# RMS scale of both MLPs moved from the up-projection outputs to the down-projection read-out

A Trainium2 kernel in raw Bass, reviewed for correctness before it was run.

## The reference

~~~python
import math
import jax, jax.numpy as jnp
from jax import lax
import numpy as np
D_MODEL = 2048
BATCH = 1
SEQ = 256
DEPTH = 2
CHUNK = 64
EPS = 1e-6
D_MIX = D_MODEL
D_LRU = D_MIX // 2
LRU_BLOCKS = 16
LRU_BLOCK = D_LRU // LRU_BLOCKS
CONV_WIDTH = 4
LRU_C = 8.0
HEAD_DIM = 64
N_Q_HEADS = (D_MIX - D_LRU) // HEAD_DIM
N_KV_HEADS = 2
Q_PER_KV = N_Q_HEADS // N_KV_HEADS
Q_DIM = N_Q_HEADS * HEAD_DIM
KV_DIM = N_KV_HEADS * HEAD_DIM
IN_COLS = 2 * D_LRU + Q_DIM + 2 * KV_DIM
WINDOW = 128
WINDOW_CHUNKS = WINDOW // CHUNK
S5_GROUP = 16
S5_GROUPS = D_MODEL // S5_GROUP
S5_STATE = 64
D_FF = 4 * D_MODEL
N_EVEN = (DEPTH + 1) // 2
N_ODD = DEPTH // 2
NEG_INF = -1e30
kernel_name = "hybrid_rglru_swa_sink_s5_trunk"
def rmsnorm(x, g):
    xf = x.astype(jnp.float32)
    y = xf * lax.rsqrt(jnp.mean(xf * xf, axis=-1, keepdims=True) + EPS) * g.astype(jnp.float32)
    return y.astype(x.dtype)
def _linear_combine(c1, c2):
    a1, b1 = c1
    a2, b2 = c2
    return a1 * a2, a2 * b1 + b2
def causal_depthwise_conv(x, w, b):
    L = x.shape[1]
    xp = jnp.pad(x, ((0, 0), (CONV_WIDTH - 1, 0), (0, 0)))
    y = b + xp[:, 0:L] * w[0]
    for k in range(1, CONV_WIDTH):
        y = y + xp[:, k:k + L] * w[k]
    return y
def rg_lru(x, w_a, b_a, w_x, b_x, lam):
    B_, L, _ = x.shape
    xf = x.astype(jnp.float32)
    xb = xf.reshape(B_, L, LRU_BLOCKS, LRU_BLOCK)
    r = jax.nn.sigmoid(jnp.einsum('blhi,hij->blhj', xb, w_a.astype(jnp.float32)).reshape(B_, L, D_LRU)
                       + b_a.astype(jnp.float32))
    i = jax.nn.sigmoid(jnp.einsum('blhi,hij->blhj', xb, w_x.astype(jnp.float32)).reshape(B_, L, D_LRU)
                       + b_x.astype(jnp.float32))
    log_a = -LRU_C * r * jax.nn.softplus(-lam.astype(jnp.float32))
    a = jnp.exp(log_a)
    u = jnp.sqrt(-jnp.expm1(2.0 * log_a)) * (i * xf)
    _, h = lax.associative_scan(_linear_combine, (a, u), axis=1)
    return h
def swa_sink_attention(q, k, v, q_gain, k_gain, sinks):
    B_, L = q.shape[:2]
    n_chunks = L // CHUNK
    q = rmsnorm(q.astype(jnp.float32), q_gain)
    k = rmsnorm(k.astype(jnp.float32), k_gain)
    v = v.astype(jnp.float32)
    qc = q.reshape(B_, n_chunks, CHUNK, N_KV_HEADS, Q_PER_KV, HEAD_DIM)
    def band(t):
        t = t.reshape(B_, n_chunks, CHUNK, N_KV_HEADS, HEAD_DIM)
        tp = jnp.pad(t, ((0, 0), (WINDOW_CHUNKS - 1, 0), (0, 0), (0, 0), (0, 0)))
        return jnp.concatenate([tp[:, s:s + n_chunks] for s in range(WINDOW_CHUNKS)], axis=2)
    kb, vb = band(k), band(v)
    chunk_idx = jnp.arange(n_chunks)[:, None]
    key_slot = jnp.arange(WINDOW_CHUNKS * CHUNK)[None, :] // CHUNK
    valid = chunk_idx >= (WINDOW_CHUNKS - 1 - key_slot)
    scores = jnp.einsum('bnqkgd,bnjkd->bnkgqj', qc, kb) * (HEAD_DIM ** -0.5)
    scores = jnp.where(valid[None, :, None, None, None, :], scores, NEG_INF)
    sink = sinks.astype(jnp.float32).reshape(N_KV_HEADS, Q_PER_KV)[None, None, :, :, None, None]
    m = jnp.maximum(jnp.max(scores, axis=-1, keepdims=True), sink)
    p = jnp.exp(scores - m)
    denom = jnp.sum(p, axis=-1, keepdims=True) + jnp.exp(sink - m)
    o = jnp.einsum('bnkgqj,bnjkd->bnqkgd', p / denom, vb)
    return o.reshape(B_, L, Q_DIM)
def s5_grouped(u, lam_re, lam_im, log_step, b_re, b_im, c_re, c_im, d_skip):
    B_, L, _ = u.shape
    uf = u.astype(jnp.float32).reshape(B_, L, S5_GROUPS, S5_GROUP)
    lam = lax.complex(lam_re.astype(jnp.float32), lam_im.astype(jnp.float32))
    step = jnp.exp(log_step.astype(jnp.float32))[:, None]
    lam_bar = jnp.exp(lam * step)
    b = lax.complex(b_re.astype(jnp.float32), b_im.astype(jnp.float32))
    b_bar = ((lam_bar - 1.0) / lam)[:, :, None] * b
    bu = jnp.einsum('blgh,gph->blgp', uf.astype(jnp.complex64), b_bar)
    a = jnp.broadcast_to(lam_bar, bu.shape)
    _, h = lax.associative_scan(_linear_combine, (a, bu), axis=1)
    c = lax.complex(c_re.astype(jnp.float32), c_im.astype(jnp.float32))
    y = jnp.real(jnp.einsum('blgp,ghp->blgh', h, c)) \
        + d_skip.astype(jnp.float32).reshape(S5_GROUPS, S5_GROUP) * uf
    return y.reshape(B_, L, D_MODEL)
def setup_inputs(seed: int = 0) -> dict:
    key = jax.random.key(seed)
    ks = jax.random.split(key, 32)
    f32 = jnp.float32
    nrm = lambda k, shape, s: jax.random.normal(k, shape, f32) * s
    x = jax.random.normal(ks[0], (BATCH, SEQ, D_MODEL), f32)
    mix_norm_e = 1.0 + nrm(ks[1], (N_EVEN, D_MODEL), 0.02)
    w_in_e = nrm(ks[2], (N_EVEN, D_MODEL, IN_COLS), D_MODEL ** -0.5)
    conv_w = nrm(ks[3], (N_EVEN, CONV_WIDTH, D_LRU), CONV_WIDTH ** -0.5)
    conv_b = nrm(ks[4], (N_EVEN, D_LRU), 0.01)
    lru_wa = nrm(ks[5], (N_EVEN, LRU_BLOCKS, LRU_BLOCK, LRU_BLOCK), LRU_BLOCK ** -0.5)
    lru_ba = nrm(ks[6], (N_EVEN, D_LRU), 0.01)
    lru_wx = nrm(ks[7], (N_EVEN, LRU_BLOCKS, LRU_BLOCK, LRU_BLOCK), LRU_BLOCK ** -0.5)
    lru_bx = nrm(ks[8], (N_EVEN, D_LRU), 0.01)
    a_pow = jax.random.uniform(ks[9], (N_EVEN, D_LRU), f32, 0.9, 0.999)
    s = a_pow ** (1.0 / LRU_C)
    lru_lambda = jnp.log(s) - jnp.log1p(-s)
    q_gain = 1.0 + nrm(ks[10], (N_EVEN, HEAD_DIM), 0.02)
    k_gain = 1.0 + nrm(ks[11], (N_EVEN, HEAD_DIM), 0.02)
    sinks = nrm(ks[12], (N_EVEN, N_Q_HEADS), 0.5)
    w_out_e = nrm(ks[13], (N_EVEN, D_MIX, D_MODEL), D_MIX ** -0.5)
    mix_norm_o = 1.0 + nrm(ks[14], (N_ODD, D_MODEL), 0.02)
    n_idx = jnp.broadcast_to(jnp.arange(S5_STATE, dtype=f32), (N_ODD, S5_GROUPS, S5_STATE))
    s5_lam_re = -0.5 + nrm(ks[15], (N_ODD, S5_GROUPS, S5_STATE), 0.01)
    s5_lam_im = jnp.pi * n_idx + nrm(ks[16], (N_ODD, S5_GROUPS, S5_STATE), 0.01)
    s5_log_step = jax.random.uniform(ks[17], (N_ODD, S5_GROUPS), f32, math.log(1e-3), math.log(1e-1))
    s5_b_re = nrm(ks[18], (N_ODD, S5_GROUPS, S5_STATE, S5_GROUP), (2 * S5_GROUP) ** -0.5)
    s5_b_im = nrm(ks[19], (N_ODD, S5_GROUPS, S5_STATE, S5_GROUP), (2 * S5_GROUP) ** -0.5)
    s5_c_re = nrm(ks[20], (N_ODD, S5_GROUPS, S5_GROUP, S5_STATE), 0.5)
    s5_c_im = nrm(ks[21], (N_ODD, S5_GROUPS, S5_GROUP, S5_STATE), 0.5)
    s5_d = nrm(ks[22], (N_ODD, D_MODEL), 1.0)
    w_glu = nrm(ks[23], (N_ODD, D_MODEL, 2 * D_MODEL), D_MODEL ** -0.5)
    ffn_norm = 1.0 + nrm(ks[24], (DEPTH, D_MODEL), 0.02)
    w_up = nrm(ks[25], (DEPTH, D_MODEL, D_FF), D_MODEL ** -0.5)
    w_down = nrm(ks[26], (DEPTH, D_FF, D_MODEL), D_FF ** -0.5)
    return {"x": x, "mix_norm_e": mix_norm_e, "w_in_e": w_in_e, "conv_w": conv_w, "conv_b": conv_b,
            "lru_wa": lru_wa, "lru_ba": lru_ba, "lru_wx": lru_wx, "lru_bx": lru_bx,
            "lru_lambda": lru_lambda, "q_gain": q_gain, "k_gain": k_gain, "sinks": sinks,
            "w_out_e": w_out_e, "mix_norm_o": mix_norm_o, "s5_lam_re": s5_lam_re,
            "s5_lam_im": s5_lam_im, "s5_log_step": s5_log_step, "s5_b_re": s5_b_re,
            "s5_b_im": s5_b_im, "s5_c_re": s5_c_re, "s5_c_im": s5_c_im, "s5_d": s5_d,
            "w_glu": w_glu, "ffn_norm": ffn_norm, "w_up": w_up, "w_down": w_down}
def reference(x, mix_norm_e, w_in_e, conv_w, conv_b, lru_wa, lru_ba, lru_wx, lru_bx, lru_lambda,
              q_gain, k_gain, sinks, w_out_e, mix_norm_o, s5_lam_re, s5_lam_im, s5_log_step,
              s5_b_re, s5_b_im, s5_c_re, s5_c_im, s5_d, w_glu, ffn_norm, w_up, w_down):
    B_, L, _ = x.shape
    split_at = [D_LRU, 2 * D_LRU, 2 * D_LRU + Q_DIM, 2 * D_LRU + Q_DIM + KV_DIM]
    for layer in range(DEPTH):
        j = layer // 2
        if layer % 2 == 0:
            h = rmsnorm(x, mix_norm_e[j])
            proj = h @ w_in_e[j]
            x_br, gate_br, q, k, v = jnp.split(proj, split_at, axis=-1)
            x_br = causal_depthwise_conv(x_br, conv_w[j], conv_b[j])
            y_lru = rg_lru(x_br, lru_wa[j], lru_ba[j], lru_wx[j], lru_bx[j], lru_lambda[j]) \
                * jax.nn.gelu(gate_br.astype(jnp.float32))
            y_att = swa_sink_attention(q.reshape(B_, L, N_Q_HEADS, HEAD_DIM),
                                       k.reshape(B_, L, N_KV_HEADS, HEAD_DIM),
                                       v.reshape(B_, L, N_KV_HEADS, HEAD_DIM),
                                       q_gain[j], k_gain[j], sinks[j])
            mixed = jnp.concatenate([y_lru, y_att], axis=-1).astype(x.dtype)
            x = x + mixed @ w_out_e[j]
        else:
            h = rmsnorm(x, mix_norm_o[j])
            y = s5_grouped(h, s5_lam_re[j], s5_lam_im[j], s5_log_step[j], s5_b_re[j], s5_b_im[j],
                           s5_c_re[j], s5_c_im[j], s5_d[j])
            g = jax.nn.gelu(y).astype(x.dtype) @ w_glu[j]
            val, gate = jnp.split(g, 2, axis=-1)
            x = x + val * jax.nn.sigmoid(gate)
        h = rmsnorm(x, ffn_norm[layer])
        x = x + jnp.square(jax.nn.relu(h @ w_up[layer])) @ w_down[layer]
    return x
_drawn_inputs = setup_inputs
def setup_inputs(seed=0):
    import zlib
    import numpy as np
    out = dict(_drawn_inputs(seed))
    spreads = {}
    factors = {'mix_norm_e': 6.058,
     'conv_b': 8.342,
     'lru_ba': 48.781,
     'lru_bx': 46.082,
     'q_gain': 8.0,
     'k_gain': 8.0,
     'sinks': 8.0,
     'mix_norm_o': 184.435,
     's5_lam_re': 200.0,
     'ffn_norm': 8.0}
    for name, (base, spread) in spreads.items():
        noise = np.random.default_rng([zlib.crc32(name.encode()), seed]).standard_normal(out[name].shape)
        drawn = base * np.exp(spread * noise) if base else spread * noise
        out[name] = __import__('jax').numpy.asarray(drawn.astype(out[name].dtype))
    for name, factor in factors.items():
        out[name] = (out[name] * factor).astype(out[name].dtype)
    return out
~~~

## The kernel before

This version passed the check below.

Parts that the change does not touch are left out, as marked.

~~~python
from contextlib import ExitStack, contextmanager
import math
import concourse.bass as bass
from concourse import mybir
F32 = mybir.dt.float32
F32R = mybir.dt.float32r
ACT = mybir.ActivationFunctionType
ALU = mybir.AluOpType
AX = mybir.AxisListType
P = 128
D = 2048
L = 256
KC = D // P
EPS = 1e-6
DL = D // 2
LC = DL // P
NKV = 2
NH = 2 * LC + NKV
HD = 64
CH = 64
NCH = L // CH
QKV0 = 2 * DL
LRU_C = 8.0
FF = 4 * D
QTR = FF // D
UK = 4
NU = KC // UK
TW = 2 * P
NT = 64
TPC = 4
SH = 16
CT = 4
NC4 = L // CT
NSLOT = 6
S_IN, S_OUT, S_DIR, S_COS, S_SIN, S_ALL = 0, 512, 1024, 1280, 1536, 2048
TWO_PI_INV = 1.0 / (2.0 * math.pi)
MAGIC = 1.5 * 2.0 ** 23
PI_HI = 6.28125
PI_MID = 0.0019350051879882812
PI_LO = 2.0 * math.pi - PI_HI - PI_MID
PI_CLAMP = 3.1415925
NP2 = 32 + NH
V_ALONE = 13
INPUTS_AHEAD = 3
P_Q = 0
P_KV = P_Q + 4
P_XB = P_KV + 1
P_GT = P_XB + 4
P_OUT = P_GT + 4
P_MLP0 = P_OUT + 8
P_GLU = P_MLP0 + 16 * QTR
# ... lines 52 to 54 left out
SLOT_SUM, SLOT_WIDE, SLOT_Q = 1, 4, 5
# ... lines 56 to 58 left out
N_PCOL = 120
C_BA, C_BX, C_LAM, C_QG, C_KG = 0, 8, 16, 24, 25
N_PCOL2 = 26
N_PAR = 20
class Tally:
# ... lines 64 to 68 left out
    def skip(self, n):
        self.count += n
        self.seen += n
    def inc(self, ins):
        ins.then_inc(self.sem, 1)
        self.skip(1)
    def wait(self, eng, n=1):
        self.skip(n)
        eng.wait_ge(self.sem, self.value)
    def again(self, eng):
        eng.wait_ge(self.sem, self.value)
@contextmanager
def trips(eng, n, *per_trip):
    entry = [t.value for t, _ in per_trip]
    seen = [t.seen for t, _ in per_trip]
# ... lines 84 to 91 left out
def trunk_kernel(nc, x, mix_norm_e, w_in_e, conv_w, conv_b, lru_wa, lru_ba, lru_wx, lru_bx, lru_lambda,
# ... lines 93 to 96 left out
    with ctx:
        def sb(name, shape, dt=F32, on=ctx):
            return on.enter_context(nc.sbuf_tensor(name, shape, dt))
        def sem(name):
            return ctx.enter_context(nc.semaphore(name))
        par_d = nc.dram_tensor("s5_params", (KC, P, S_ALL), F32, kind="Internal").ap()
        u_d = nc.dram_tensor("s5_u", (KC, P, L), F32, kind="Internal").ap()
        y_d = nc.dram_tensor("s5_y_d", (KC, P, L), F32, kind="Internal").ap()
# ... lines 105 to 158 left out
        with ExitStack() as o:
            slot_over_sums = sb("slot_over_sums", [P, S_ALL], on=o)
        cross = sb("cross", [P, 2, 2, L])
        sq = sb("sq", [P, 2, L])
        ss = sb("ss", [P, 2, L])
        rs = sb("rs", [P, L])
        nv = sb("nv", [P, L])
        nw = sb("nw", [P, L])
        xsq = sb("xsq", [P, 2])
        xss = sb("xss", [P, 4, 2])
        with ExitStack() as o:
            cti = sb("cti", [P, 2, TPC, HD + 2 * SH], on=o)
            turn8 = sb("turn8", [P, 2, NT, 8], on=o)
        slot_last = sb("slot_last", [P, S_ALL])
        ident = sb("ident", [P, P])
        ones = sb("ones", [P, P])
        pcol = sb("pcol", [P, N_PCOL])
        pcol2 = sb("pcol2", [P, N_PCOL2])
        lcol = sb("lcol", [P, 2, NT])
# ... lines 178 to 189 left out
        ps = ctx.enter_context(nc.psum_tensor("ps", [P, 4, 512], F32))
        px = ctx.enter_context(nc.psum_tensor("px", [P, 4, 512], F32))
# ... lines 192 to 305 left out
        W = [s5w[:, k, :] for k in range(20)]
# ... lines 307 to 310 left out
        S = [ls[:, k, :] for k in range(6)]
# ... lines 312 to 328 left out
        GLU_PIECES = ((0, 0), (0, 1), (1, 0), (2, 0), (2, 1), (1, 1), (3, 0), (3, 1), (4, 0), (4, 1))
# ... lines 330 to 348 left out
        def inputs_beside(c):
            return {0: (3, 4), 1: (5,), 2: (6, 7), 3: (8,), 4: (9, 10), 5: (11,)}.get(c, (c + 6,) if c < KC - 6 else ())
        def sum_bank(n):
            return px[:, 0 if n in (2, 3) else 3, 0:L]
        def prepared_at(c):
# ... lines 354 to 362 left out
        def gate_half(h):
            return cross[:, h].rearrange("p c l -> p (c l)")
        def block_banks(g0, b):
            return 2 * ((g0 + b) % 2)
        def gain(col):
            return pcol[:, bass.ds(col, 1)]
        def double_pairs(eng, n_pairs, body, *per_pair, first=0, last=0):
            for j in range(first):
                body(j, j % 2)
# ... lines 372 to 379 left out
        def _(sp):
# ... lines 381 to 490 left out
            for b in range(3):
                sp.wait_ge(pair_read, g + 2 * (b + 1))
                sp.dma_start(frames[:, :, bass.ts(b, 512)], xin[:, :, bass.ts(b, 512)]).then_inc(out_stored, 16)
            for h in range(2):
                sp.wait_ge(pair_read, g + 7 + h)
                sp.dma_start(frames[:, h, bass.ts(3, 512)], xin[:, h, bass.ts(3, 512)]).then_inc(out_stored, 16)
            sp.wait_ge(out_stored, 16 * 5)
        @block.tensor
        def _(pe):
            mm = nc.tensor.matmul
            pe.wait_ge(consts, 1)
            pe.wait_ge(gain_loaded, 16)
            nc.tensor.transpose(px[:, 3, 0:KC], prow[0:KC, :], ident[0:KC, 0:KC]).then_inc(gain_t, 1)
            def channels_major(i):
                pe.wait_ge(x_loaded[i // 2], 16)
# ... lines 506 to 512 left out
            def first_unit(u):
# ... lines 514 to 523 left out
                last.then_inc(unit_done, 1)
            def token_block(g, d, at, freed, by_halves=False, beside=None):
                pe.wait_ge(pair_read, freed)
                def products(u, h):
                    for c in range(2):
# ... lines 529 to 548 left out
            def opening(form, b, A):
# ... lines 550 to 552 left out
                for c, low in order:
                    if low:
                        mm(ps[:, b, 0:L], Wl[:, 0, c, 0:P], A[:, c, 0:L], start=False, stop=False)
                    else:
                        mm(ps[:, b, :], Wh[:, 0, c, 0:P], A[:, c, :], start=(c == 0), stop=False)
            def pair(g, d, A, ready=None, base=0, per_unit=0, turn=0, beside=None, freed=None, form=None):
                b = 2 * d
                if freed is not None:
                    pe.wait_ge(pair_read, freed)
                elif not (isinstance(g, int) and g < 2):
                    pe.wait_ge(pair_read, g - 1)
                for s in range(NU):
                    pe.wait_ge(lo_split, g * NU + (s + 1))
# ... lines 566 to 609 left out
            for a in range(2):
                last = mm(sum_bank(1)[:, bass.ts(a, P)], ones[:, :], sq[:, a, 0:P], start=True, stop=True)
            last.then_inc(rms_sum, 1)
            def head_sums(j):
                pe.wait_ge(qk_sq, j + 1)
# ... lines 615 to 700 left out
            for g in range(P_XB, P_OUT):
                pair(g, g % 2, A1, beside=lambda s: beside((g - P_XB) * NU + s))
            def turn_back(j, banks, read, at, back=None):
                pe.wait_ge(read, at)
                for c in range(4):
                    for h in range(2):
                        last = nc.tensor.transpose(banks[:, c // 2, c % 2 * L + h * P:c % 2 * L + h * P + P],
                                                   xin[:, h, (4 * j + c) * P:(4 * j + c) * P + P], ident[:, :])
                    if c % 2:
                        last.then_inc(x_back, 1)
            def frame_sum(norm, diags):
                pe.wait_ge(diag_ready, diags)
                for a in range(2):
                    last = mm(sum_bank(norm)[:, bass.ts(a, P)], ones[:, :], sq[:, a, 0:P], start=True, stop=True)
                last.then_inc(rms_sum, 1)
            for u in range(8 * NU):
                b, n = out_unit(u)
                if u == 0:
                    pe.wait_ge(pair_read, P_OUT - 1)
                if u == 4:
                    pe.wait_ge(pair_read, P_OUT)
                if u == 8:
                    pe.wait_ge(gates_sg, LC)
                if u == 12:
# ... lines 725 to 766 left out
                if n == prepared_at(0):
                    s5_c_columns(0)
                for c in range(KC):
                    if n == prepared_at(c) + 1:
                        s5_rows_and_kernels(c)
                        if c + 1 < KC:
                            s5_c_columns(c + 1)
            def first_mlp(g0, a1_at, a1_unit, a2_at):
                def last_block(s):
                    if s == 1:
                        turn_back(3, out_banks(3), pair_read, P_MLP0)
                    if s == 2:
                        frame_sum(2, 2)
                def down_beside(q, b, u):
                    if u % NU == NU - 1:
                        prepare(q * 16 + 8 + 2 * b + u // NU)
                    if q == QTR - 1 and b and u == 1:
                        if b == 1:
                            pe.wait_ge(kx_ready, KC)
                        if b == 2:
                            pe.wait_ge(ct_ready, KC)
                        if b == 3:
# ... lines 789 to 807 left out
            def s5_in(c):
# ... lines 809 to 813 left out
                if c == 1:
                    pe.wait_ge(pair_read, P_GLU)
                if 2 <= c < V_ALONE:
                    pe.wait_ge(s5_rot, c - 1)
# ... lines 818 to 836 left out
                    for k in range(2):
                        for g in range(2):
                            own = slice(64 * g, 64 * g + 64)
                            n = S_OUT + (2 * t + k) * HD
                            last = mm(y_bank()[own, t, :], slot_of(c)[own, n:n + HD], pp[own, c % 2, 0, t, k, 0:NC4],
                                      start=False, stop=(k == 1))
                last.then_inc(s5_y, 1)
            turn_back(3, u_banks(3), pair_read, P_GLU)
            pe.wait_ge(uc_ready, 6)
            pe.wait_ge(diag_ready, 4)
            for h in range(2):
                n = NC4 // 2
                last = mm(sum_bank(3)[:, h * n:h * n + n], pos4[:, :], sq[:, h, 0:n], start=True, stop=True)
            last.then_inc(rms_sum, 1)
            pe.wait_ge(rms_var, 3)
            def glu_products(j, u, h):
                s, w = divmod(u, 2)
                for c in range(2):
                    k = 2 * s + c
                    high = A2[:, k, h * P:h * P + P]
                    low = A2[:, k, L + h * P:L + h * P + P]
                    to = glu_bank(j, w, h)
                    mm(to, high, wide(Wh, u % NU)[:, c], start=(k == 0), stop=False)
                    mm(to, high, wide(Wl, u % NU)[:, c], start=False, stop=False)
                    last = mm(to, low, wide(Wh, u % NU)[:, c], start=False, stop=(k == KC - 1))
                return last
            def glu_piece(n):
# ... lines 864 to 872 left out
                if h == 1 and u != 2:
                    last.then_inc(unit_done, 2 if u == 1 else 1)
            def glu_block(j, first):
                if j:
                    pe.wait_ge(a1_ready, 16 + 2 * (j - 1))
                    pe.wait_ge(pair_read, P_GLU + 4 * (j - 1))
                for u in range(first, 4 * NU):
                    pe.wait_ge(lo_split, (P_GLU + 4 * j) * NU + u + 1)
# ... lines 881 to 893 left out
                if c >= 8:
                    glu_piece(c - 8)
            s5_out(KC - 2)
            glu_piece(8)
            s5_out(KC - 1)
            glu_piece(9)
            glu_block(0, 5)
            for j in range(1, 4):
                glu_block(j, 0)
            def token_mlp(g0, a1_at, a1_unit, a2_at, norm):
                def entry_form(q, j):
                    if q == 0:
                        return j if 1 <= j <= 3 else None
                    return 3 if j == 0 else None
                def last_block(s):
                    if s == 1:
                        turn_back(3, px, x_glu, 8)
                    if s == 2:
                        frame_sum(norm, 6)
                for q in range(QTR):
                    for j in range(8):
                        g = q * 16 + j + g0
                        freed = g - 1
                        if j == 0:
                            freed = g - 2 if q else g0 - 4
                        if q == 0 and j == 1:
                            freed = g0 - 4
                        pair(g, g % 2, A1, a1_ready, a1_at, a1_unit, freed=freed,
                             beside=last_block if q == 0 and j == 0 else None,
                             form=entry_form(q, j))
                    for b in range(4):
                        g = q * 16 + (g0 + 8 + 2 * b)
                        token_block(g, block_banks(g0, b), q * 8 + a2_at, g - 2 if b else g - 1,
                                    by_halves=q == QTR - 1 and b == 3)
            token_mlp(P_MLP1, 16, 2, 64, 4)
        @block.scalar
        def _(act):
            fn = nc.scalar.activation
            act.dma_start(prow[0:KC, :], mix_norm_e[0].rearrange("(c p) -> c p", p=P)).then_inc(gain_loaded, 16)
            hi = Tally(op_hi)
            hid = Tally(hid_ready)
            var = Tally(rms_var)
            root = Tally(rms_root)
            gate = Tally(gated)
            act.preload_act_table(ACT.Copy)
            def split(g, s):
# ... lines 940 to 942 left out
                fn(Wh[:, s], raw[:, s], ACT.Copy).then_inc(hi_split, 1)
            def cross_terms(d, banks=None):
                banks = ps[:, 2 * d:2 * d + 2, :] if banks is None else banks
                fn(cross[:, d], banks[:, :, L:2 * L], ACT.Copy).then_inc(crossed, 1)
            def pair(g, d, nxt=True, before=None, beside=None, late=0):
                if nxt:
                    for s in range(NU - late):
# ... lines 950 to 956 left out
                for s in range(NU - late, NU):
                    split(g + 1, s)
            def rms():
                act.preload_act_table(ACT.Sqrt)
                var.wait(act)
                root.inc(fn(rs[:, :], nv[:, :], ACT.Sqrt))
            def frame_squares(j, read, at, per_half, halves=(0, 1)):
                for h in halves:
                    act.wait_ge(read, at + per_half * (h + 1))
# ... lines 966 to 969 left out
                    xss_done[0] += 1
            def operand_back(j, banks, col, at):
                for c in range(4):
                    if c % 2 == 0:
# ... lines 974 to 989 left out
            for a in range(2):
                if a:
                    act.wait_ge(x_squares, a)
                fn(la.rearrange("p c t -> p (c t)"), xin[:, a, :], ACT.Square, accum_out=xsq[:, a:a + 1]).then_inc(x_squares, 1)
            split(2, 0)
            split(2, 1)
# ... lines 996 to 1049 left out
            def beside(n):
                if n == SLOT_SUM:
                    act.wait_ge(qk_var, 1)
                    fn(root18[:, :], nv[0:NH, :], ACT.Sqrt).then_inc(qk_root, 1)
                if n == SLOT_Q:
                    act.wait_ge(kd_ready, 1)
# ... lines 1056 to 1081 left out
            def decay_root(h):
                act.wait_ge(lru_m2, h + 1)
                fn(lt[:, 4 * h:4 * h + 4], lt[:, 4 * h:4 * h + 4], ACT.Sqrt).then_inc(lru_m, 1)
            def lru_high(h):
                act.wait_ge(lru_u, LC)
# ... lines 1087 to 1145 left out
                              uc[:, b].rearrange("p c j n -> p c (j n)")).then_inc(u_stored[b], 16)
            def first_mlp(g0):
                def up(j, d, q, beside=None):
                    pair(q * 16 + j + g0, (g0 + d) % 2, beside=beside)
                    hid.wait(act)
                    c = (g0 + d) % 2
                    hi.inc(fn(A2[:, bass.ds(j * 2, 2), 0:L], cross[:, c], ACT.Copy))
                def first_up(s):
                    if s == 0:
                        frame_squares(3, pair_read, P_MLP0 - 2, 1)
                        act.preload_act_table(ACT.Sqrt)
                    if s == 1:
                        operand_back(3, out_banks(3), G_FF0, 0)
                    if s == 2:
                        var.wait(act)
                        root.inc(fn(rs[:, :], nv[:, :], ACT.Sqrt))
                def down_beside(q, n, s):
                    if q < QTR - 1:
                        prepare(q * 16 + 8 + n, s)
                    elif n >= 2 and s == 0 and n % 2 == 0:
                        frame_squares(n // 2 - 1, pair_read, q * 16 + (g0 + 8 + n - 2), 1)
                    elif n >= 2 and s in (1, 3) and n % 2 == 0:
                        i = n - 2 + s // 2
                        scaled_input(i)
                        stored_input(i)
# ... lines 1171 to 1203 left out
            def s5_high(c):
                act.wait_ge(y_loaded[c % 4], 16 * (c // 4 + 1))
                fn(A2[:, c, 0:L].rearrange("p (n j) -> p n j", j=CT), yt[:, c % 4, :].rearrange("p (j n) -> p n j", j=CT),
                   ACT.Copy).then_inc(s5_hi, 1)
            var.wait(act)
            root.inc(fn(rss[:, :], nv[:, 0:NC4], ACT.Sqrt))
            scaled_input(7)
# ... lines 1211 to 1235 left out
            def glu_gates(j):
                act.wait_ge(unit_done, (P_GLU + 4 * j + 4) * NU)
                if j:
                    act.wait_ge(x_glu, 2 * j)
                for h in range(2):
                    gate.inc(fn(gate_half(h), glu_bank(j, 1, h), ACT.Sigmoid))
# ... lines 1242 to 1249 left out
                        operand_back(j - 1, other_banks(j), G_FF1, 16)
            def token_mlp(g0):
                def up(j, d, q=0):
                    first = isinstance(q, int) and q == 0 and isinstance(j, int) and j == 0
                    pair(q * 16 + j + g0, (g0 + d) % 2, beside=last_operand if first else None)
                    hid.wait(act)
                    c = (g0 + d) % 2
                    hi.inc(fn(A2[:, bass.ds(j * 2, 2), 0:L], cross[:, c], ACT.Copy))
                def last_operand(s):
                    if s == 0:
                        frame_squares(3, x_glu, 6, 1)
                        act.preload_act_table(ACT.Sqrt)
                    if s == 1:
                        operand_back(3, px, G_FF1, 16)
                    if s == 2:
                        var.wait(act)
                        root.inc(fn(rs[:, :], nv[:, :], ACT.Sqrt))
                def downs(q, n=8):
                    for j in range(n):
                        for s in range(NU):
                            split(q * 16 + (g0 + 9 + j), s)
                double_pairs(act, 8, up, (hi, 2), (hid, 2), first=2)
                downs(0)
                with trips(act, QTR - 2, (hi, 8), (hid, 8)) as q:
                    double_pairs(act, 8, lambda j, d: up(j, d, q + 1), (hi, 2), (hid, 2))
                    downs(q + 1)
# ... lines 1276 to 1279 left out
        def _(dve):
# ... lines 1281 to 1292 left out
            def parameters():
# ... lines 1294 to 1297 left out
                nc.vector.tensor_copy(lcol[:, :, :], row[:, 146:146 + P].rearrange("p (k j) -> p k j", k=2))
                nc.vector.tensor_copy(scol[:, :], row[:, 274:274 + NT + LC]).then_inc(par_ready, 1)
                dve.wait_ge(par_ready, 1)
                link(nc.vector.tensor_reduce(idm[:, :], ident.rearrange("p (g h j) -> p j h g", g=2, j=CT)[:, CT - 1], AX.X,
# ... lines 1302 to 1308 left out
            dve.wait_ge(gain_t, 1)
            nc.vector.tensor_copy(pcol[:, 0:KC], px[:, 3, 0:KC]).then_inc(gain_ready, 1)
            dve.wait_ge(gain_ready, 1)
            for i in range(KC // 2):
                hi.wait(dve)
                src = px[:, i % 3, :].rearrange("p (c t) -> p c t", c=2)
                for c in range(2):
# ... lines 1316 to 1322 left out
            def inv_root(v, r, w, done=None):
# ... lines 1324 to 1329 left out
                else:
                    tt(r, r, w, ALU.mult).then_inc(done, 1)
            def rms():
                sums.wait(dve)
                ts(nv[:, :], sum_bank(sums.value), 1.0 / D, EPS, ALU.mult, ALU.add).then_inc(rms_var, 1)
                root.wait(dve)
                inv_root(nv[:, :], rs[:, :], nw[:, :])
            rs2 = rs[:, :].unsqueeze(1).to_broadcast([P, 2, L])
            def pair(g, d, nxt=True, before=None, beside=None, dest=None, late=0, after=None):
                if nxt:
                    for s in range(NU - late):
# ... lines 1341 to 1345 left out
                evict(g, d, dest, after=after)
            def evict(g, d, dest=None, banks=None, after=None):
                dve.wait_ge(crossed, g + 1 if after is None else after)
                banks = ps[:, 2 * d:2 * d + 2, :] if banks is None else banks
                tt(cross[:, d] if dest is None else dest, banks[:, :, 0:L], cross[:, d], ALU.add).then_inc(pair_read, 1)
                dve.wait_ge(pair_read, g + 1)
            def projection(g, d, dest, **kw):
                pair(g, d, **kw)
                link(tt(dest, cross[:, d], rs2, ALU.mult))
            def operand_back(j, banks, col):
                for c in range(4):
                    if c % 2 == 0:
                        hi.wait(dve)
                    k = 4 * j + c
                    last = stt(A1[:, k, L:2 * L], banks[:, c // 2, c % 2 * L:c % 2 * L + L], gain(col + k),
                               A1[:, k, 0:L].bitcast(F32), ALU.mult, ALU.subtract)
                    if c % 2:
                        last.then_inc(a1_ready, 1)
            def block_read(b, h, banks):
                to = xin[:, h, bass.ts(b, 512)]
                tt(to, banks[:, h, :], to, ALU.add).then_inc(pair_read, 1)
            def frame_diagonals(n):
                dve.wait_ge(xss_ready, n)
                link(nc.vector.tensor_reduce(xsq[:, :], xss.rearrange("p b h -> p h b"), AX.X, ALU.add))
                for h in range(2):
                    ts(sq[:, h, 0:P], ident[:, :], xsq[:, h:h + 1], None, ALU.mult).then_inc(diag_ready, 1)
            def s5_arguments(part):
                def turns(out_, turn):
                    link(ts(tmp, hb, TWO_PI_INV, turn, ALU.mult, ALU.add))
                    link(ts(tmp, tmp, MAGIC, None, ALU.add))
                    link(ts(tmp, tmp, -MAGIC, None, ALU.add))
                    link(stt(out_, tmp, -PI_HI, hb, ALU.mult, ALU.add))
                def reduced(out_, turn):
                    link(stt(out_, tmp, -PI_MID, out_, ALU.mult, ALU.add))
                    link(stt(out_, tmp, -PI_LO, out_, ALU.mult, ALU.add))
# ... lines 1381 to 1397 left out
            def s5_inverses(part):
                if part == 0:
                    dve.wait_ge(s5_exp, 2)
                    link(ts(t1, th, -1.0, 1.0, ALU.mult, ALU.add))
                    nc.vector.reciprocal(t1, t1).then_inc(s5_inverse, 1)
                if part == 1:
                    link(tt(n2, lre, lre, ALU.mult))
                    link(tt(W[17], lim, lim, ALU.mult))
                    link(tt(n2, n2, W[17], ALU.add))
                    nc.vector.reciprocal(n2, n2).then_inc(s5_inverse, 1)
                if part == 2:
                    link(ts(S[2], S[1], 2.0, None, ALU.add))
                    nc.vector.reciprocal(S[2], S[2]).then_inc(s5_inverse, 1)
            def head_squares(j):
                if j >= 2:
# ... lines 1413 to 1418 left out
            for half in range(2):
                ts(sq[:, half, 0:P], ident[:, :], xsq[:, half:half + 1], None, ALU.mult).then_inc(squared, 4)
            split(2, 0)
            split(2, 1)
# ... lines 1423 to 1445 left out
            def softmax_norm(i):
                d = i % 2
                dve.wait_ge(expd, i + 1)
                link(tt(am[:, d, 4, :], am[:, d, 2, :], am[:, d, 3, :], ALU.add))
                nc.vector.reciprocal(am[:, d, 4, :], am[:, d, 4, :]).then_inc(sum_inverse, 1)
            def attended(i):
                hi.wait(dve)
                tt(A2[:, LC + i, L:2 * L], px[:, 3, 0:L], A2[:, LC + i, 0:L].bitcast(F32), ALU.subtract)\
                    .then_inc(a2_ready, 1)
            def normed(i, half):
                return stt(qT[:, i], qT[:, i], pcol2[:, C_QG:C_QG + 1], wide_root(half), ALU.mult, ALU.mult)
            def beside(n):
                if n == SLOT_SUM:
                    dve.wait_ge(qk_sum, 5)
                    ts(nv[0:NH, :], px[0:NH, 3, L:2 * L], 1.0 / HD, EPS, ALU.mult, ALU.add).then_inc(qk_var, 1)
                    dve.wait_ge(v_t, 1)
                    nc.vector.tensor_copy(vw[:, :, :], px[:, 2, 0:3 * P].rearrange("p (w n) -> p w n", w=3))\
# ... lines 1463 to 1468 left out
                if n == SLOT_WIDE:
# ... lines 1470 to 1472 left out
                    nc.vector.tensor_copy(kd[0:64, 0, :], kvT[0:64, 0, :])
                    nc.vector.tensor_copy(kd[64:P, 1, :], kvT[64:P, 0, :]).then_inc(kd_ready, 1)
                    normed(0, 0)
                    normed(1, 1).then_inc(q_normed, 1)
# ... lines 1477 to 1492 left out
            for g in range(P_XB, P_OUT):
                j = g - P_XB
                dest = xb[:, 2 * j:2 * j + 2, 3:3 + L] if j < 4 else gT[:, 2 * j - 8:2 * j - 6, :]
                if g < P_OUT - 1:
                    pair(g, g % 2, beside=lambda s: beside(j * NU + s))
                    tt(dest, cross[:, g % 2], rs2, ALU.mult).then_inc(xb_ready if j < 4 else g_ready, 1)
            for s in range(NU):
                split(P_OUT, s)
# ... lines 1501 to 1503 left out
            def last_gate():
                g = P_OUT - 1
                evict(g, g % 2)
                tt(gT[:, LC - 2:LC, :], cross[:, g % 2], rs2, ALU.mult).then_inc(g_ready, 1)
            def decay_gain(h):
                c = slice(4 * h, 4 * h + 4)
                dve.wait_ge(lru_sq, h + 1)
                stt(lt[:, c], la[:, c], 1.0, lt[:, c], ALU.add, ALU.mult).then_inc(lru_m2, 1)
            def lru_input(h):
                c = slice(4 * h, 4 * h + 4)
# ... lines 1514 to 1524 left out
            def lru_low(h):
                for c in range(4 * h, 4 * h + 4):
                    hi.wait(dve)
                    tt(A2[:, c, L:2 * L], gT[:, c], A2[:, c, 0:L].bitcast(F32), ALU.subtract).then_inc(a2_ready, 1)
            last_gate()
# ... lines 1530 to 1549 left out
                    dve.wait_ge(unit_done, P_OUT * NU + 4 * (b + 5))
                    for h in range(2):
                        block_read(b, h, out_banks(b))
                out_split(u)
                if u in (26, 30, 34):
                    operand_back((u - 26) // 4, out_banks((u - 26) // 4), G_FF0)
            dve.wait_ge(unit_done, P_OUT * NU + 8 * NU)
            for h in range(2):
                block_read(3, h, out_banks(3))
            def up(g0, j, d, q=0, quarter0=True, beside=None, after=None):
                c = (g0 + d) % 2
                pair(q * 16 + j + g0, c, beside=beside, after=after,
                     before=rms if quarter0 and isinstance(j, int) and j == 0 else None)
                link(tt(cross[:, c], cross[:, c], rs2, ALU.mult))
                stt(cross[:, c], cross[:, c], 0.0, cross[:, c], ALU.max, ALU.mult).then_inc(hid_ready, 1)
                hi.wait(dve)
                k = bass.ds(j * 2, 2)
                tt(A2[:, k, L:2 * L], cross[:, c], A2[:, k, 0:L].bitcast(F32), ALU.subtract).then_inc(a2_ready, 1)
            def downs(g0, q, beside=None, halved=None):
                for b in range(4):
                    g = q * 16 + (g0 + 8 + 2 * b)
                    last = b == 3 and halved is not None
                    for u in range(NU if last else 2 * NU):
                        split(g + 1 + u // NU, u % NU)
                        if beside:
                            beside(2 * b + u // NU, u % NU)
                    if last:
                        dve.wait_ge(half_done, halved)
                        block_read(b, 0, ps[:, block_banks(g0, b):block_banks(g0, b) + 2, :])
                        if g0 == P_MLP0:
                            for u in range(NU, NU + 2):
                                split(g + 1 + u // NU, u % NU)
                    dve.wait_ge(unit_done, (g + 2) * NU)
                    for h in range(1 if last else 0, 2):
                        block_read(b, h, ps[:, block_banks(g0, b):block_banks(g0, b) + 2, :])
            def token_mlp(g0):
                def last_operand(s):
                    if s == 0:
                        frame_diagonals(24)
                    if s == 1:
                        operand_back(3, px, G_FF1)
                    if s == 2:
                        rms()
                def token_up(j, d, q=0):
                    first = isinstance(q, int) and q == 0 and isinstance(j, int) and j == 0
                    up(g0, j, d, q, False, after=q * 8 + j + (CROSSED1 + 1),
                       beside=last_operand if first else None)
                double_pairs(dve, 8, token_up, (hi, 2), (seq, 2), first=2)
                downs(g0, 0)
                with trips(dve, QTR - 2, (hi, 8), (seq, 8)) as q:
                    double_pairs(dve, 8, lambda j, d: token_up(j, d, q + 1), (hi, 2), (seq, 2))
                    downs(g0, q + 1)
                double_pairs(dve, 8, lambda j, d: token_up(j, d, QTR - 1), (hi, 2), (seq, 2))
                downs(g0, QTR - 1, halved=2)
            def prepare(n, s):
                for c in range(KC):
                    if n == prepared_at(c) + 2 and s == 2:
                        dve.wait_ge(win_ready, c + 1)
                        dve.wait_ge(kd1_ready, c + 1)
                        to = kx[:, c].rearrange("p (b t h) -> p b t h", b=2, t=2)
                        diagonal = kd1[:, c % 2].rearrange("p (b t) h -> p b t h", b=2)
                        link(tt(to, win_bank()[:, :, :, 0:SH], diagonal, ALU.add))
                        tt(to, win_bank()[:, :, :, SH + 2 * HD:2 * SH + 2 * HD], to, ALU.add).then_inc(kx_ready, 1)
            def first_mlp(g0):
                def first_up(s):
                    if s == 0:
                        frame_diagonals(8)
                    if s == 1:
                        operand_back(3, out_banks(3), G_FF0)
                    if s == 2:
                        rms()
                for q in range(QTR - 1):
                    for j in range(8):
                        up(g0, j, j % 2, q, False, after=q * 8 + j + (CROSSED0 + 1),
                           beside=first_up if q == 0 and j == 0 else lambda s: prepare(q * 16 + j, s))
                    downs(g0, q, beside=lambda n, s: prepare(q * 16 + 8 + n, s))
                double_pairs(dve, 8, lambda j, d: up(g0, j, d, QTR - 1, False, after=j + (8 * (QTR - 1) + CROSSED0 + 1)),
                             (hi, 2), (seq, 2))
                downs(g0, QTR - 1, halved=1)
            first_mlp(P_MLP0)
            dve.wait_ge(xss_ready, 16)
            link(nc.vector.tensor_reduce(xsq[:, :], xss.rearrange("p b h -> p h b"), AX.X, ALU.add))
            for h in range(2):
                ts(sq[:, h, 0:NC4 // 2], pos32[:, :], xsq[:, h:h + 1], None, ALU.mult).then_inc(diag_ready, 1)
            sums.wait(dve)
            ts(nv[:, 0:NC4], sum_bank(3)[:, 0:NC4], 1.0 / D, EPS, ALU.mult, ALU.add).then_inc(rms_var, 1)
            root.wait(dve)
            inv_root(nv[:, 0:NC4], rss[:, :], nw[:, 0:NC4], done=rss_ready)
            dve.wait_ge(rss_ready, 1)
# ... lines 1639 to 1672 left out
            def glu_read(j):
                for h in range(2):
                    gate.wait(dve)
                    tt(gate_half(h), glu_bank(j, 0, h), gate_half(h), ALU.mult).then_inc(pair_read, 2)
                    dve.wait_ge(pair_read, P_GLU + 4 * j + 2 * h + 2)
                    to = xin[:, h, bass.ts(j, 512)]
                    tt(to, to, gate_half(h), ALU.add).then_inc(x_glu, 1)
            for j in range(4):
                for u in range(4 if j else 8, 16 + 4):
# ... lines 1682 to 1688 left out
        def _(pool):
# ... lines 1690 to 1838 left out
            def load_c(k, s5_c):
                pool.dma_start(craw[:, k], s5_c[0].rearrange("g h p -> (g h) p").rearrange("(c p) n -> p c n", p=P))\
                    .then_inc(c_loaded, 16)
            pool.wait_ge(pair_read, P_OUT + 4)
            load_b(0, s5_b_re)
            pool.wait_ge(pair_read, P_OUT + 6)
            load_b(1, s5_b_im)
            pool.dma_start(dcol[CT - 1::CT, :], s5_d[0].rearrange("(t q) -> q t", q=2 * SH), allow_slow_non_contiguous=True)\
# ... lines 1847 to 1987 left out
_INS = ["x", "mix_norm_e", "w_in_e", "conv_w", "conv_b", "lru_wa", "lru_ba", "lru_wx", "lru_bx", "lru_lambda",
        "q_gain", "k_gain", "sinks", "w_out_e", "mix_norm_o", "s5_lam_re", "s5_lam_im", "s5_log_step",
        "s5_b_re", "s5_b_im", "s5_c_re", "s5_c_im", "s5_d", "w_glu", "ffn_norm", "w_up", "w_down"]
_OUTS = [((1, L, D), "float32")]
def kernel(**inputs):
# ... lines 1993 to 1998 left out
    for name in _INS:
        a = _np.ascontiguousarray(inputs[name])
        arrays[f"in_{name}_dram"] = a
        args.append(nc.dram_tensor(f"in_{name}_dram", a.shape, _mybir.dt.from_np(a.dtype), kind="ExternalInput").ap())
    for i, (shape, dtype) in enumerate(_OUTS):
        dt = _mybir.dt.from_np(_np.dtype(dtype))
        args.append(nc.dram_tensor(f"out_{i}_dram", shape, dt, kind="ExternalOutput").ap())
# ... lines 2006 to 2010 left out
~~~

## The change

ReLU squared is homogeneous of degree two, so each token's RMS factor can leave the hidden layer and return as 1/(mean square + EPS) on the down-projection result. Tokens lie on partitions there, so the factor becomes a `[P, 1]` scalar in the existing residual add. This removes the diagonal matmul, the square root and one wide multiply per up pair from both MLPs. It also takes the last block's squares off the path to the last operand.

~~~diff
--- before.py
+++ after.py
@@ -164,8 +164,9 @@
         rs = sb("rs", [P, L])
         nv = sb("nv", [P, L])
         nw = sb("nw", [P, L])
         xsq = sb("xsq", [P, 2])
+        rsq = sb("rsq", [P, 2])
         xss = sb("xss", [P, 4, 2])
         with ExitStack() as o:
             cti = sb("cti", [P, 2, TPC, HD + 2 * SH], on=o)
             turn8 = sb("turn8", [P, 2, NT, 8], on=o)
@@ -707,13 +708,8 @@
                         last = nc.tensor.transpose(banks[:, c // 2, c % 2 * L + h * P:c % 2 * L + h * P + P],
                                                    xin[:, h, (4 * j + c) * P:(4 * j + c) * P + P], ident[:, :])
                     if c % 2:
                         last.then_inc(x_back, 1)
-            def frame_sum(norm, diags):
-                pe.wait_ge(diag_ready, diags)
-                for a in range(2):
-                    last = mm(sum_bank(norm)[:, bass.ts(a, P)], ones[:, :], sq[:, a, 0:P], start=True, stop=True)
-                last.then_inc(rms_sum, 1)
             for u in range(8 * NU):
                 b, n = out_unit(u)
                 if u == 0:
                     pe.wait_ge(pair_read, P_OUT - 1)
@@ -772,12 +768,10 @@
                         if c + 1 < KC:
                             s5_c_columns(c + 1)
             def first_mlp(g0, a1_at, a1_unit, a2_at):
                 def last_block(s):
-                    if s == 1:
+                    if s == 0:
                         turn_back(3, out_banks(3), pair_read, P_MLP0)
-                    if s == 2:
-                        frame_sum(2, 2)
                 def down_beside(q, b, u):
                     if u % NU == NU - 1:
                         prepare(q * 16 + 8 + 2 * b + u // NU)
                     if q == QTR - 1 and b and u == 1:
@@ -842,14 +836,14 @@
                                       start=False, stop=(k == 1))
                 last.then_inc(s5_y, 1)
             turn_back(3, u_banks(3), pair_read, P_GLU)
             pe.wait_ge(uc_ready, 6)
-            pe.wait_ge(diag_ready, 4)
+            pe.wait_ge(diag_ready, 2)
             for h in range(2):
                 n = NC4 // 2
                 last = mm(sum_bank(3)[:, h * n:h * n + n], pos4[:, :], sq[:, h, 0:n], start=True, stop=True)
             last.then_inc(rms_sum, 1)
-            pe.wait_ge(rms_var, 3)
+            pe.wait_ge(rms_var, 2)
             def glu_products(j, u, h):
                 s, w = divmod(u, 2)
                 for c in range(2):
                     k = 2 * s + c
@@ -899,18 +893,16 @@
             glu_piece(9)
             glu_block(0, 5)
             for j in range(1, 4):
                 glu_block(j, 0)
-            def token_mlp(g0, a1_at, a1_unit, a2_at, norm):
+            def token_mlp(g0, a1_at, a1_unit, a2_at):
                 def entry_form(q, j):
                     if q == 0:
                         return j if 1 <= j <= 3 else None
                     return 3 if j == 0 else None
                 def last_block(s):
                     if s == 1:
                         turn_back(3, px, x_glu, 8)
-                    if s == 2:
-                        frame_sum(norm, 6)
                 for q in range(QTR):
                     for j in range(8):
                         g = q * 16 + j + g0
                         freed = g - 1
@@ -924,9 +916,9 @@
                     for b in range(4):
                         g = q * 16 + (g0 + 8 + 2 * b)
                         token_block(g, block_banks(g0, b), q * 8 + a2_at, g - 2 if b else g - 1,
                                     by_halves=q == QTR - 1 and b == 3)
-            token_mlp(P_MLP1, 16, 2, 64, 4)
+            token_mlp(P_MLP1, 16, 2, 64)
         @block.scalar
         def _(act):
             fn = nc.scalar.activation
             act.dma_start(prow[0:KC, :], mix_norm_e[0].rearrange("(c p) -> c p", p=P)).then_inc(gain_loaded, 16)
@@ -1151,15 +1143,11 @@
                     c = (g0 + d) % 2
                     hi.inc(fn(A2[:, bass.ds(j * 2, 2), 0:L], cross[:, c], ACT.Copy))
                 def first_up(s):
                     if s == 0:
-                        frame_squares(3, pair_read, P_MLP0 - 2, 1)
-                        act.preload_act_table(ACT.Sqrt)
-                    if s == 1:
                         operand_back(3, out_banks(3), G_FF0, 0)
                     if s == 2:
-                        var.wait(act)
-                        root.inc(fn(rs[:, :], nv[:, :], ACT.Sqrt))
+                        frame_squares(3, pair_read, P_MLP0 - 2, 1)
                 def down_beside(q, n, s):
                     if q < QTR - 1:
                         prepare(q * 16 + 8 + n, s)
                     elif n >= 2 and s == 0 and n % 2 == 0:
@@ -1255,16 +1243,12 @@
                     hid.wait(act)
                     c = (g0 + d) % 2
                     hi.inc(fn(A2[:, bass.ds(j * 2, 2), 0:L], cross[:, c], ACT.Copy))
                 def last_operand(s):
-                    if s == 0:
-                        frame_squares(3, x_glu, 6, 1)
-                        act.preload_act_table(ACT.Sqrt)
                     if s == 1:
                         operand_back(3, px, G_FF1, 16)
                     if s == 2:
-                        var.wait(act)
-                        root.inc(fn(rs[:, :], nv[:, :], ACT.Sqrt))
+                        frame_squares(3, x_glu, 6, 1)
                 def downs(q, n=8):
                     for j in range(n):
                         for s in range(NU):
                             split(q * 16 + (g0 + 9 + j), s)
@@ -1363,13 +1347,19 @@
                         last.then_inc(a1_ready, 1)
             def block_read(b, h, banks):
                 to = xin[:, h, bass.ts(b, 512)]
                 tt(to, banks[:, h, :], to, ALU.add).then_inc(pair_read, 1)
-            def frame_diagonals(n):
+            def scaled_block_read(b, h, banks):
+                to = xin[:, h, bass.ts(b, 512)]
+                stt(to, banks[:, h, :], rsq[:, h:h + 1], to, ALU.mult, ALU.add).then_inc(pair_read, 1)
+            def frame_scale(n):
                 dve.wait_ge(xss_ready, n)
                 link(nc.vector.tensor_reduce(xsq[:, :], xss.rearrange("p b h -> p h b"), AX.X, ALU.add))
-                for h in range(2):
-                    ts(sq[:, h, 0:P], ident[:, :], xsq[:, h:h + 1], None, ALU.mult).then_inc(diag_ready, 1)
+                link(ts(xsq[:, :], xsq[:, :], 1.0 / D, EPS, ALU.mult, ALU.add))
+                link(nc.vector.reciprocal(rsq[:, :], xsq[:, :]))
+                link(tt(xsq[:, :], xsq[:, :], rsq[:, :], ALU.mult))
+                link(ts(xsq[:, :], xsq[:, :], -1.0, 2.0, ALU.mult, ALU.add))
+                link(tt(rsq[:, :], rsq[:, :], xsq[:, :], ALU.mult))
             def s5_arguments(part):
                 def turns(out_, turn):
                     link(ts(tmp, hb, TWO_PI_INV, turn, ALU.mult, ALU.add))
                     link(ts(tmp, tmp, MAGIC, None, ALU.add))
@@ -1555,13 +1545,11 @@
                     operand_back((u - 26) // 4, out_banks((u - 26) // 4), G_FF0)
             dve.wait_ge(unit_done, P_OUT * NU + 8 * NU)
             for h in range(2):
                 block_read(3, h, out_banks(3))
-            def up(g0, j, d, q=0, quarter0=True, beside=None, after=None):
+            def up(g0, j, d, q=0, beside=None, after=None):
                 c = (g0 + d) % 2
-                pair(q * 16 + j + g0, c, beside=beside, after=after,
-                     before=rms if quarter0 and isinstance(j, int) and j == 0 else None)
-                link(tt(cross[:, c], cross[:, c], rs2, ALU.mult))
+                pair(q * 16 + j + g0, c, beside=beside, after=after)
                 stt(cross[:, c], cross[:, c], 0.0, cross[:, c], ALU.max, ALU.mult).then_inc(hid_ready, 1)
                 hi.wait(dve)
                 k = bass.ds(j * 2, 2)
                 tt(A2[:, k, L:2 * L], cross[:, c], A2[:, k, 0:L].bitcast(F32), ALU.subtract).then_inc(a2_ready, 1)
@@ -1574,33 +1562,31 @@
                         if beside:
                             beside(2 * b + u // NU, u % NU)
                     if last:
                         dve.wait_ge(half_done, halved)
-                        block_read(b, 0, ps[:, block_banks(g0, b):block_banks(g0, b) + 2, :])
+                        scaled_block_read(b, 0, ps[:, block_banks(g0, b):block_banks(g0, b) + 2, :])
                         if g0 == P_MLP0:
                             for u in range(NU, NU + 2):
                                 split(g + 1 + u // NU, u % NU)
                     dve.wait_ge(unit_done, (g + 2) * NU)
                     for h in range(1 if last else 0, 2):
-                        block_read(b, h, ps[:, block_banks(g0, b):block_banks(g0, b) + 2, :])
+                        scaled_block_read(b, h, ps[:, block_banks(g0, b):block_banks(g0, b) + 2, :])
             def token_mlp(g0):
                 def last_operand(s):
-                    if s == 0:
-                        frame_diagonals(24)
                     if s == 1:
                         operand_back(3, px, G_FF1)
-                    if s == 2:
-                        rms()
+                    if s == 3:
+                        frame_scale(24)
                 def token_up(j, d, q=0):
                     first = isinstance(q, int) and q == 0 and isinstance(j, int) and j == 0
-                    up(g0, j, d, q, False, after=q * 8 + j + (CROSSED1 + 1),
+                    up(g0, j, d, q, after=q * 8 + j + (CROSSED1 + 1),
                        beside=last_operand if first else None)
-                double_pairs(dve, 8, token_up, (hi, 2), (seq, 2), first=2)
+                double_pairs(dve, 8, token_up, (hi, 2), first=2)
                 downs(g0, 0)
-                with trips(dve, QTR - 2, (hi, 8), (seq, 8)) as q:
-                    double_pairs(dve, 8, lambda j, d: token_up(j, d, q + 1), (hi, 2), (seq, 2))
+                with trips(dve, QTR - 2, (hi, 8)) as q:
+                    double_pairs(dve, 8, lambda j, d: token_up(j, d, q + 1), (hi, 2))
                     downs(g0, q + 1)
-                double_pairs(dve, 8, lambda j, d: token_up(j, d, QTR - 1), (hi, 2), (seq, 2))
+                double_pairs(dve, 8, lambda j, d: token_up(j, d, QTR - 1), (hi, 2))
                 downs(g0, QTR - 1, halved=2)
             def prepare(n, s):
                 for c in range(KC):
                     if n == prepared_at(c) + 2 and s == 2:
@@ -1612,20 +1598,17 @@
                         tt(to, win_bank()[:, :, :, SH + 2 * HD:2 * SH + 2 * HD], to, ALU.add).then_inc(kx_ready, 1)
             def first_mlp(g0):
                 def first_up(s):
                     if s == 0:
-                        frame_diagonals(8)
-                    if s == 1:
                         operand_back(3, out_banks(3), G_FF0)
-                    if s == 2:
-                        rms()
+                    if s == 3:
+                        frame_scale(8)
                 for q in range(QTR - 1):
                     for j in range(8):
-                        up(g0, j, j % 2, q, False, after=q * 8 + j + (CROSSED0 + 1),
+                        up(g0, j, j % 2, q, after=q * 8 + j + (CROSSED0 + 1),
                            beside=first_up if q == 0 and j == 0 else lambda s: prepare(q * 16 + j, s))
                     downs(g0, q, beside=lambda n, s: prepare(q * 16 + 8 + n, s))
-                double_pairs(dve, 8, lambda j, d: up(g0, j, d, QTR - 1, False, after=j + (8 * (QTR - 1) + CROSSED0 + 1)),
-                             (hi, 2), (seq, 2))
+                double_pairs(dve, 8, lambda j, d: up(g0, j, d, QTR - 1, after=j + (8 * (QTR - 1) + CROSSED0 + 1)), (hi, 2))
                 downs(g0, QTR - 1, halved=1)
             first_mlp(P_MLP0)
             dve.wait_ge(xss_ready, 16)
             link(nc.vector.tensor_reduce(xsq[:, :], xss.rearrange("p b h -> p h b"), AX.X, ALU.add))
~~~

## The check

The check is the build for the chip, then a run in the instruction-level simulator with its race detector on. The run must end, and the outputs must be finite and agree with the reference within bounds. The ways it can end:

A. it passes
B. a data race: two accesses to the same memory (SBUF, PSUM or DRAM) that nothing orders, a PSUM bank conflict among them
C. a semaphore race: a wait that different increments can meet, or an increment or clear that is not ordered with a wait and can change what the wait sees
D. deadlock or hang: instructions wait on each other for ever, whether the build finds the cycle, the simulator stops, or the run times out
E. NaN or inf turns up in an output or on the way
F. wrong values: finite, but they differ from the reference by more than the check allows
G. a read of memory that was never written or still holds another tile's data, or an access out of bounds
H. the build refuses the kernel: no space, an operand or instruction that the hardware rules do not allow, or a check of the builder such as low-precision accumulation
I. the chip stops the program with an error

## The review, before the run

**Algebra and layout.** `relu(s*h)^2 = s^2*relu(h)^2`, and the down product is linear per token, so `s^2` can be applied last. `xss[:, j, h]` sums the channels of block `j` on each token's partition, and `xsq[:, h]` belongs to half `h`. `scaled_block_read` uses `rsq[:, h:h + 1]` on `banks[:, h, :]` and adds `xin[:, h, ...]`: same token, same half. The output projection keeps plain `block_read`. The operand form (PSUM tensor, `[P, 1]` pointer, SBUF tensor) already exists in `operand_back`.

**Numerics.** `frame_scale` forms v = sum/D + EPS, r = 1/v, then r(2 - vr), a correct Newton step. Unscaled hidden values grow with x and the gain of about 8, but their squares stay far below the fp32 limit. The high/low split is relative to magnitude, so precision holds.

**Semaphore totals.**
- `rms_sum`, `rms_var` and `rms_root` drop from four increments to two: the opening norm and the S5 norm. The PE wait goes from 3 to 2. The ACT and DVE tallies count themselves, and S5 names `sum_bank(3)` explicitly on both sides.
- `diag_ready` is now incremented only by S5, twice, and PE waits for 2.
- `xss_ready` still reaches 8, 16 and 24.
- `seq`: each `up` held exactly one `link`, matching `(seq, 2)` and `(seq, 8)`. That link is gone, and so are those entries. The new links run in the unrolled first pair only (`first=2`, or the Python loop in `first_mlp`).
- `pair_read` still rises by one per block read.

**Ordering inside `up`.** Without the multiply, `stt` reads `cross` directly after `evict`, which ends with `dve.wait_ge(pair_read, g + 1)`, so the write has landed. The later low-part read is covered by `hid_ready` → ACT → `hi.wait(dve)`.

**Deadlock in the first MLP.** PE's `turn_back` at s=0 waits for `pair_read` P_MLP0, produced by `block_read(3, ...)` before DVE enters the MLP. ACT and DVE run `operand_back` at s=0 in the same `hi` order. PE's unit 3 waits on `a1_ready`. ACT's squares at s=2 need only earlier reads. DVE's `frame_scale(8)` at s=3 follows them. No cycle appears. In the second MLP, `operand_back` stays at s=1, squares wait for `x_glu` 7 and 8, and `frame_scale(24)` comes last.

**Buffers used again.**
- `xss` is overwritten by ACT in the last quarter's downs. DVE's reduction precedes `hid_ready`, which ACT waits on.
- `rsq` is written and linked before any down read. Its second write follows DVE waits on higher `pair_read` values.
- `xsq` is chained by links.
- `out_banks(3)`: ACT reads, then DVE reads, then `a1_ready` frees PE, as before.
- On DVE, `sq` is now written only by S5 after the head stage, behind `xss_ready` 16.

**Space.** `rsq` is 8 bytes per partition. It comes after `cross`, `sq` and `ss`, which fill exactly the 2048 floats of `slot_over_sums`, so it does not fall under that overlay. The total SBUF budget is not visible.

**Tables.** Dropping `preload_act_table(ACT.Sqrt)` looks performance-only: `decay_root` calls its function with no preload beside it.

**Least trusted place.** `frame_squares` hides its scratch output. It moved behind `operand_back`, and ACT lost its `var.wait` before `cross_terms`. A scratch in `cross` would leave a same-engine overwrite unordered, and one in the last A1 chunk would be corrupted operand data. A separate scratch is safe, and `xss_done` suggests scratch reuse is already ordered by `xss_ready`. A hidden wait on an old `rms_*` total would hang, but every visible one was renumbered.

Chances: A 0.78, B 0.07, C 0.01, D 0.06, E 0.01, F 0.03, G 0.01, H 0.02, I 0.01.

Forecast: A.

## The result

The version passed the check. It also gave the right result on a Trainium2 chip.

## Why

The algebra and the counts visible in the diff agree, and the run confirms the values. No earlier attempt at this change and no run with a part removed is shown. The points below therefore rest on reading the code, on the pass in the simulator and on the chip run.

**Moving the scale.** The factor is positive, so it passes through `stt(cross[:, c], cross[:, c], 0.0, cross[:, c], ALU.max, ALU.mult)` as its square, and the down product is linear for each token. `frame_scale` forms the mean square plus EPS, takes a reciprocal and applies one Newton step. That is the square of the reference's `rsqrt`, so no square root is needed. The gain stays in `operand_back`. Using the inverse root itself, or scaling `block_read` in the output projection, would give wrong values (not run).

**Token layout.** In the up pairs tokens lie on the free axis, so the factor had to be a `[P, L]` tile. In the down blocks they lie on partitions, and `rsq[:, h:h + 1]` is paired with `banks[:, h, :]`. Swapping the half index would scale each token by the norm of the token on the same partition in the other half (not run).

**Removed multiply.** The deleted `link(tt(...))` also separated two accesses to `cross` on one engine. The new predecessor is `evict`, which ends in `dve.wait_ge(pair_read, g + 1)`. The remaining `stt` therefore reads a finished tile. The Trainium skill, on the VectorE page, reports that consecutive Vector instructions can read stale data without a semaphore. Had `evict` lacked that wait, this would have been an unordered read.

**Writing and reading `rsq`.** All six steps of `frame_scale` go through `link`, and they run at s=3 of the first pair, before any down block. The second MLP rewrites `rsq` only after DVE has passed `dve.wait_ge(pair_read, P_GLU + 4 * j + 2 * h + 2)`. The value P_GLU is P_MLP0 + 64, and each quarter adds 8 pairs and 8 block reads. Every read by the first MLP is therefore finished by then.

**Absolute counts.** The opening and S5 norms now give `rms_sum`, `rms_var` and `rms_root` two increments each. PE's wait became `pe.wait_ge(rms_var, 2)`. `diag_ready` is raised only by S5, twice, against `pe.wait_ge(diag_ready, 2)`. Leaving 3 or 4 there would have stopped PE, because the missing increments no longer exist (not run).

**Loop counts.** Each `up` lost its only visible link, so `(seq, 2)` and `(seq, 8)` had to leave `double_pairs` and `trips`. The new links run only in Python-unrolled pairs. A stale entry would have told the bookkeeping about increments that never come.

**New order in the first MLP.** PE's `turn_back`, ACT's `operand_back` and DVE's `operand_back` all moved to s=0. The transposes wait for P_MLP0 reads, which DVE issues before it enters the MLP. ACT's squares at s=2 feed DVE's wait for `xss_ready` 8 at s=3. Moving only one of the three engines was not run, and the visible lines do not settle whether it would have broken this order.

**Not settled.** The scratch output of `frame_squares` and all of `trips` after its first two lines are not visible here. The pass shows that no race was reported there in this run. It does not show which line provides the ordering. The range of the unscaled hidden values is not bounded here; the pass shows only that nothing overflowed and that the outputs agreed on these inputs.

## On a chip

A simulator pass may leave open effects that depend on real timing. Here the chip run also gave the right result, so those effects did not show in that run. That run does not prove every interleaving safe.

## The review in hindsight

The forecast was right. The deciding steps were the ordering inside `up`, where the review saw that `evict` "ends with `dve.wait_ge(pair_read, g + 1)`", and the recount of `rms_*`, `diag_ready` and `seq`. Those are places where the deletion could have removed a needed wait or left one that nothing meets.

One step was thinner than it sounds. The claim that the unscaled squares "stay far below the fp32 limit" was given without a bound. The doubt about the scratch of `frame_squares` was rightly left open, and the run closed it only by its outcome.

## What to carry to other kernels

When a change deletes a step, list what the step did besides arithmetic: waits that ordered other accesses, increments counted in absolute totals, and per-trip counts declared to a loop helper. Check that each later wait, on every engine, matches the new total. When a scale moves through a nonlinearity, check that it can pass at all, the power it picks up and which axis the tokens lie on at the new place.
